# A change to a kernel

A Trainium2 kernel in Tile. Each change is traced through the code before it is run; then its result is given, and at the end why.

## The inputs

From the reference program:

~~~python
D_MODEL = 1024
BATCH = 1
SEQ = 512
DEPTH = 1
DEC_BATCH = 8
DEC_SEQ = 4
PAST_LEN = 1024
PAGE_SIZE = 128
MIX_WIDTH = D_MODEL
HEAD_DIM = 64
RWKV_WIDTH = MIX_WIDTH // 2
RWKV_HEADS = RWKV_WIDTH // HEAD_DIM
ATTN_WIDTH = MIX_WIDTH - RWKV_WIDTH
ATTN_HEADS = ATTN_WIDTH // HEAD_DIM
KV_HEADS = 2
GROUP = ATTN_HEADS // KV_HEADS
DECAY_LORA = 64
AAA_LORA = 64
GATE_LORA = 128
N_RW_COLS = 3 * RWKV_WIDTH + DECAY_LORA + AAA_LORA + GATE_LORA
N_IN_COLS = N_RW_COLS + ATTN_WIDTH + 2 * KV_HEADS * HEAD_DIM
LNX_EPS = 64e-5
WINDOW = 128
ATT_BLOCK = 128
ATTN_SCALE = HEAD_DIM ** -0.5
ROPE_THETA = 500000.0
ROT_DIM = HEAD_DIM // 4
N_META = 16
N_KEYS = 128
N_EXPERTS = N_KEYS * N_KEYS
PEER_HEADS = 8
PEER_TOPK = 16
D_KEY = 256
D_HALF = D_KEY // 2
PEER_BLOCK = 256
NORM_EPS = 1e-5
NEG_INF = -1e30
F32 = jnp.float32
kernel_name = 'hymba_rwkv7_swa_sink_peer_step'
~~~

The reference program's inputs, by name, type and shape:

~~~text
x_prompt: float32 [1, 512, 1024]
x_sample: float32 [8, 4, 1024]
cache_k_win: float32 [1, 8, 128, 2, 64]
cache_v_win: float32 [1, 8, 128, 2, 64]
state_wkv: float32 [1, 8, 8, 64, 64]
state_shift: float32 [1, 8, 1024]
meta_tokens: float32 [16, 1024]
norm1_g: float32 [1, 1024]
w_in: float32 [1, 1024, 2560]
mu_shift: float32 [1, 1792]
w0: float32 [1, 512]
w_lora_w2: float32 [1, 64, 512]
a0: float32 [1, 512]
w_lora_a2: float32 [1, 64, 512]
w_lora_g2: float32 [1, 128, 512]
k_k: float32 [1, 512]
k_a: float32 [1, 512]
r_k: float32 [1, 8, 64]
lnx_w: float32 [1, 512]
lnx_b: float32 [1, 512]
attn_sinks: float32 [1, 8]
w_out: float32 [1, 1024, 1024]
norm2_g: float32 [1, 1024]
w_query: float32 [1, 1024, 2048]
sub_keys: float32 [1, 2, 128, 128]
expert_u: float32 [1, 16384, 1024]
expert_v: float32 [1, 16384, 1024]
final_norm_g: float32 [1024]
~~~

## The kernel

This version passes the check below. Parts that the changes do not touch are left out, as marked.

~~~python
from contextlib import ExitStack
import itertools
import numpy as np
import concourse.bass as bass
import concourse.tile as tile
from concourse import mybir
from concourse._compat import with_exitstack
F32 = mybir.dt.float32
I32 = mybir.dt.int32
U32 = mybir.dt.uint32
AF = mybir.ActivationFunctionType
OP = mybir.AluOpType
AX = mybir.AxisListType
PSUM = bass.MemoryType.PSUM
D = 1024
NM = 16
W = 128
NB = 8
NS = 4
HD = 64
NEG = -1e30
DECAY = float(np.exp(-0.5))
SP = 57
NT = 4
GAT = 6
NC = 568
NA = 256
LAG = 2
WST = 3
UV = 5
AHEAD = 280
RATE_G = 0.8
RATE_D = 2.4
RATE_H = 1.6
LATE = 2
GA = 6
_EARLY = set("m14 pa bt kt AR RW Bn Kn Vn g dx".split())
EARLY = 14
XB = 4
HB = 4
CONSTS = 5
ORD = [12, 13, 4, 5, 6, 7, 0, 1, 2, 3, 8, 9, 10, 11, 14, 15, 16, 17, 18, 19]
BF16 = mybir.dt.bfloat16
F32R = mybir.dt.float32r
def _constants():
    s = np.arange(128)[:, None]
    t = np.arange(128)[None, :]
    lev = np.stack([((t >> k) & 1 == 1) & ((s >> k) & 1 == 0) & (t >> (k + 1) == s >> (k + 1)) for k in range(6)], 1)
    ak = np.stack([-1.0 * (s < t), 1.0 * (s <= t)], 1)
    seq = np.full(128, -1)
    for b in range(NB):
        seq[5 * b:5 * b + 4] = b
    same = (seq[:, None] == seq[None, :]) & (seq[:, None] >= 0)
    spm = np.stack([-1.0 * (same & (s < t)), 1.0 * (same & (s <= t))], 1)[:, :, :40]
    sel = (seq[:, None] == np.arange(8)[None, :]).astype(np.float32)
    q = np.arange(128)[:, None]
    kk = np.arange(256)[None, :]
    m1 = np.where((q + 128 - kk >= 0) & (q + 128 - kk < W), 0.0, NEG)
    k0 = np.arange(144)[None, :]
    m0 = np.where((q + 16 - k0 >= 0) & (q + 16 - k0 < W), 0.0, NEG)
    b32, s32 = np.arange(32) // 4, np.arange(32) % 4
    cb, cw = np.arange(1024) // 128, np.arange(1024) % 128
    ok = (b32[:, None] == cb[None, :]) & (cw[None, :] >= s32[:, None] + 1)
    nk = (b32[:, None] == b32[None, :]) & (s32[None, :] <= s32[:, None])
    ms = np.where(np.concatenate([ok, nk], 1), 0.0, NEG)
    ms = np.tile(ms, (4, 1))
    pos = np.zeros((128, 6))
    for i in range(4):
        pos[:, i] = NM + 128 * i + np.arange(128)
    pos[:32, 4] = 1024 + s32
    pos[:16, 5] = np.arange(16)
    inv = (np.float32(500000.0) ** (-np.arange(0, 16, 2, dtype=np.float32) / np.float32(16))).astype(np.float32)
    ang = pos.astype(np.float32)[:, :, None] * inv
    rope = np.stack([np.cos(ang), np.sin(ang)], 2).astype(np.float32)
    iota16 = np.tile(np.arange(16), (128, 1))
    first = np.tile([0, 16, 32, 40, 48, 52, 56, 60] + list(range(64, 72)), (128, 1))
    hb = (np.arange(128) // 64)
    rks = np.zeros((128, 4, 8))
    for blk in range(4):
        rks[np.arange(128), blk, 2 * blk + hb] = 1.0
    bones = (hb[:, None] == hb[None, :]).astype(np.float32)
    parts = dict(lev=lev, ak=ak, spm=spm, sel=sel, m1=m1, rope=rope, iota16=iota16, first=first,
                 rks=rks, bones=bones, ms=ms, m0=m0, ident=np.eye(128), iota=np.tile(np.arange(128), (128, 1)))
    off, cols = {}, []
    n = 0
    for k, v in parts.items():
        v = np.asarray(v, np.float32)
        off[k] = (n, v.shape[1:])
        cols.append(v.reshape(128, -1))
        n += cols[-1].shape[1]
    return np.ascontiguousarray(np.concatenate(cols, 1)), off
_CONST, _OFF = _constants()
_MSO = _OFF["ms"][0]
def bc(ap, shape):
    return ap.to_broadcast(shape)
@with_exitstack
def hymba_step(ctx, tc, x_prompt, x_sample, cache_k, cache_v, state_wkv, state_shift, meta, norm1_g, w_in, mu, w0,
               w2, a0, a2, g2, k_k, k_a, r_k, lnx_w, lnx_b, sinks, w_out, norm2_g, w_query, sub_keys, eu, ev,
               fin_g, const, y_p, y_s, kw_p, vw_p, wkv_p, sh_p, kw_s, vw_s, wkv_s, sh_s):
    nc = tc.nc
    A, G, T, DM = nc.scalar, nc.gpsimd, nc.tensor, nc.sync
    marks = []
    class V:
        def __getattr__(self, name):
            def op(*args, **kw):
                r = getattr(nc.vector, name)(*args, **kw)
                marks.append(r.ins)
                return r
            return op
    V = V()
    uid = [0]
    def _t(pool, tag, bufs, shape, dt=F32):
        uid[0] += 1
        return pool.tile(list(shape), dt, tag=tag, name=f"{tag}_{uid[0]}", bufs=bufs)
    dr = ctx.enter_context(tc.tile_pool(name="dr", bufs=1, space=bass.MemoryType.DRAM))
    mscr = dr.tile([20, 128, NC], F32, name="mscr")
    hscr = dr.tile([NT, 128, D], F32, name="hscr")
    xscr = dr.tile([NT, 128, D], F32, name="xscr")
    hscr_s = dr.tile([32, D], F32, name="hscr_s")
    xscr_s = dr.tile([32, D], F32, name="xscr_s")
    sscr = dr.tile([32, 16, 128], F32, name="sscr")
    lscr = dr.tile([4, 128, 4, 128], F32, name="lscr")
    yscr = dr.tile([128, 8, 128], F32, name="yscr")
    gscr = dr.tile([16, 128, 128, 8], F32, name="gscr")
    gscr2 = dr.tile([128, 4, 128, 8], F32, name="gscr2")
    p0 = ctx.enter_context(tc.tile_pool(name="p0", bufs=1))
    fr = ctx.enter_context(ExitStack())
    cp = fr.enter_context(tc.tile_pool(name="cp", bufs=1))
    def small(n, kind, dt=F32):
        return _t(p0, "s" + kind, 4 if kind in "ABR" else 9 if kind == "C" else 7, [128, 8], dt)[:, 0:n]
    def gat(shape=(128, D)):
        return _t(p0, "gat", GAT, shape)
    def px2():
        return _t(p0, "x2", 1, [128, D])
    def ph2():
        return _t(p0, "h2", 1, [128, D])
    ident = p0.tile([128, 128], F32, name="ident")
    DM.dma_start(ident, const[:, _OFF["ident"][0]:_OFF["ident"][0] + 128])
    cst = cp.tile([128, _MSO], F32, name="cst")
    def C(name):
        o, shp = _OFF[name]
        n = int(np.prod(shp))
        a = cst[:, o:o + n]
        if len(shp) == 2:
            a = a.rearrange("p (a b) -> p a b", b=shp[1])
        elif len(shp) == 3:
            a = a.rearrange("p (a b c) -> p a b c", b=shp[1], c=shp[2])
        return a
    def transpose(out, in_):
        k = in_.shape[0]
        if in_.shape[1] == 128 and len(in_.shape) == 2:
            T.transpose(out, in_, ident[:k, :k])
        else:
            T.matmul(out, in_, ident[:k, :k], start=True, stop=True)
    few = p0.tile([128, 4], F32, name="few")
    epsn, epsg, half3, one = (few[:, i:i + 1] for i in range(4))
    for t, x in ((epsn, 1e-5), (epsg, 64e-5), (half3, 1.5), (one, 1.0)):
        V.memset(t, x)
    def rms(x, out, rows, g, kind="D", junk=None):
        ss, v, y, a = (small(1, kind)[:rows] for _ in range(4))
        A.activation(out if junk is None else junk, x, AF.Square, accum_out=ss)
        A.activation(y, ss, AF.Sqrt, scale=1.0 / D, bias=epsn[:rows])
        A.activation(v, ss, AF.Identity, scale=1.0 / D, bias=epsn[:rows])
        V.reciprocal(y, y)
        A.activation(a, y, AF.Square)
        A.mul(a, a, v)
        A.activation(a, a, AF.Identity, scale=-0.5, bias=half3[:rows])
        A.mul(y, y, a)
        V.scalar_tensor_tensor(out, x, y, g[:rows], OP.mult, OP.mult)
    hB = [[_t(p0, *(("gat", GAT) if 2 * g + x < GAT else ("x2", 1)), [128, 3, NC + 2 - NA], F32R) for x in range(2)]
          for g in range(3)]
    def project(blk, wt, ws, p, h, n, own, o, c0):
        DM.dma_start(wt, w_in[0][:, blk * 128:(blk + 1) * 128].rearrange("(k p) c -> p k c", p=128))
        wH, wL = ws
        A.copy(wH, wt)
        V.tensor_tensor(wL, wt, wH.bitcast(F32), OP.subtract)
        for k in range(8):
            H, L = h(k)
            for w, x in ((wH, H), (wH, L), (wL, H)):
                T.matmul(p[:, 0:n], w[:, k, :], x, start=(k == 0 and x is H and w is wH), stop=(k == 7 and w is wL))
        if blk < 14:
            A.mul(own[:, 0:n - 1], p[:, 1:n], om_c[:, blk:blk + 1])
            V.scalar_tensor_tensor(o[:, 0:n - 1], p[:, 0:n - 1], mu_c[:, blk:blk + 1], own[:, 0:n - 1], OP.mult, OP.add)
        else:
            A.copy(o[:, 0:n - 1], p[:, 1:n])
        DM.dma_start(mscr[blk][:, c0:c0 + n - 1], o[:, 0:n - 1])
    bones = C("bones")
    iota16, first = p0.tile([128, 16], F32, name="iota16"), p0.tile([128, 16], F32, name="first")
    for t, c in ((iota16, "iota16"), (first, "first")):
        DM.dma_start(t, const[:, _OFF[c][0]:_OFF[c][0] + 16])
    er = fr.enter_context(tc.tile_pool(name="er", bufs=1, side="right"))
    pe = fr.enter_context(tc.tile_pool(name="pe", bufs=1, space=PSUM, side="right"))
    def st(tag, bufs, shape, dt=F32):
        return _t(er if tag in _EARLY else sb, tag, bufs, shape, dt)
    def ax(shape):
        return st("ax", 3, shape)
    def dx(shape):
        return st("dx", 3, shape)
    side, due = [], [0.0]
    def beside(n):
        due[0] += n
        while side and due[0] >= 1.0:
            due[0] -= 1.0
            if next(side[0], None) is None:
                side.pop(0)
        due[0] = min(due[0], 1.0)
    def pA():
        return _t(pe, "pA", 1, [128, 512])
    def pB():
        return _t(pp, "pB", 2, [128, 512])
    def pC():
        return _t(pp, "pC", 2, [128, 512])
    def pD():
        return _t(pp, "pD", 2, [128, 512])
    def pQ():
        return _t(pe, "pQ", 1, [128, 512])
    def h_transposed(h, rows, put, ps):
        for half in range(2):
            p = ps().rearrange("p (a b) -> p a b", a=4)
            for j in range(4):
                k = 4 * half + j
                transpose(p[:, j, 0:rows], h[:rows, k * 128:(k + 1) * 128])
            put(half, p)
    Sst = cp.tile([128, 4, 64], F32, name="Sst")
    Sbd = cp.tile([128, 4, 2, 64], F32, name="Sbd")
    V.memset(Sbd, 0.0)
    def rwkv_prep(c0, n, more=None):
        special, meta_ = n == 40, n == 16
        e = n + 1
        room = [dx([128, D]) for _ in range(3)] if meta_ else None
        scratch = [st("gn", 2, [128, 512]) for _ in range(2)] if meta_ else None
        used = [0]
        pP = pQ if meta_ else pA
        m = room[2][:, 768:992].rearrange("p (a b) -> p a b", b=16) if meta_ else st("m14", 1, [128, 14, 128])[:, :, 0:n]
        for k0, k1 in ((12, 14), (0, 12)) if more else ((0, 14),):
            DM.dma_start(m[:, k0:k1], mscr[k0:k1, :, c0:c0 + n].rearrange("k p c -> p k c"))
        def pat():
            if not meta_:
                return st("pa", 6, [128, 4, 129])
            used[0] += 68
            return scratch[0][:, used[0] - 68:used[0]].rearrange("p (a b) -> p a b", b=17)
        def pa(n_=n):
            return pat()[:, :, 0:n_]
        th = m[0:64, 12, :]
        A.activation(th, th, AF.Tanh)
        if not meta_:
            gT = m[:, 13, :]
            A.activation(gT, gT, AF.Sigmoid)
        pw = pP().rearrange("p (a b) -> p a b", a=4)
        pz = (more or pP)().rearrange("p (a b) -> p a b", a=4)
        for b in range(4):
            T.matmul(pw[:, b, 0:n], lora[0:64, b * 128:(b + 1) * 128], th, start=True, stop=True)
            T.matmul(pz[:, b, 0:n], lora[64:128, b * 128:(b + 1) * 128], m[64:128, 12, :], start=True, stop=True)
        sgt = pat()
        sg = sgt.rearrange("p a b -> p (a b)")[:, 0:4 * e].rearrange("p (a b) -> p a b", a=4)
        G.memset(sg[:, :, 0:1], 0.0)
        a = pa()
        for b in range(4):
            A.activation(sg[:, b, 1:e], pw[:, b, 0:n], AF.Sigmoid, bias=w0_c[:, b:b + 1])
            A.activation(a[:, b, :], pz[:, b, 0:n], AF.Sigmoid, bias=a0_c[:, b:b + 1])
        if special:
            V.memset(sg[:, :, 5:41:5], 0.0)
        cst_ = pat()
        cs = cst_.rearrange("p a b -> p (a b)")[:, 0:4 * e].rearrange("p (a b) -> p a b", a=4)
        for b in range(4):
            V.tensor_tensor_scan(cs[:, b, :], d0s[:, 0:e] if special else bc(one, [128, e]), sg[:, b, :], 0.0, OP.mult, OP.add)
        E1 = pa(e)
        E2 = cs
        if n == 128:
            mid = small(4, "A")
            V.tensor_copy(mid, cs[:, :, 64])
            V.tensor_tensor(cs, cs, bc(mid.unsqueeze(2), [128, 4, e]), OP.subtract)
        A.activation(E1, cs, AF.Exp, scale=-DECAY)
        A.activation(E2, cs, AF.Exp, scale=DECAY)
        xr, xk, xv = m[:, 0:4, :], m[:, 4:8, :], m[:, 8:12, :]
        def bch(c):
            return bc(c.unsqueeze(2), [128, 4, n])
        kk = pa()
        G.tensor_tensor(kk, xk, bch(kk_c), OP.mult)
        sqt = pat()
        sq = sqt.rearrange("p a b -> p (a b)")[:, 0:4 * n].rearrange("p (a b) -> p a b", a=4)
        G.tensor_tensor(sq, kk, kk, OP.mult)
        pss = pP()
        T.matmul(pss[:, 0:4 * n], bones, sq.rearrange("p a b -> p (a b)"), start=True, stop=True)
        A.activation(sq.rearrange("p a b -> p (a b)"), pss[:, 0:4 * n], AF.Sqrt)
        V.tensor_scalar(sq, sq, 1e-12, None, OP.max)
        V.reciprocal(sq, sq)
        V.tensor_tensor(kk, kk, sq, OP.mult)
        if meta_:
            bt, kt = (room[2][:, o:o + 64].rearrange("p (a b) -> p a b", b=n) for o in (512, 576))
            AR = room[2][:, 640:768].rearrange("p (a c b) -> p a c b", a=4, c=2)
        else:
            bt = st("bt", 1, [128, 4, 128])[:, :, 0:n]
            kt = st("kt", 1, [128, 4, 128])[:, :, 0:n]
            if special:
                own = ax([128, D])
                AR = own[:, 672:992].rearrange("p (a c b) -> p a c b", a=4, c=2)
            else:
                AR = st("AR", 1, [128, 4, 2, 128])
        V.scalar_tensor_tensor(kt, a, -1.0, bch(ka_c), OP.add, OP.mult)
        V.scalar_tensor_tensor(kt, kt, 1.0, xk, OP.add, OP.mult)
        if not meta_:
            rk = pa()
            G.tensor_tensor(rk, xr, kt, OP.mult)
        G.tensor_tensor(bt, kk, a, OP.mult)
        V.tensor_tensor(AR[:, :, 0, :], kk, E1[:, :, 0:n], OP.mult)
        G.tensor_tensor(AR[:, :, 1, :], xr, E1[:, :, 1:e], OP.mult)
        V.tensor_tensor(bt, bt, E2[:, :, 1:e], OP.mult)
        V.tensor_tensor(kt, kt, E2[:, :, 1:e], OP.mult)
        bon = gn = None
        if not meta_:
            pbn = pP()
            for b in range(4):
                T.matmul(pbn[:n, 0:8], rk[:, b, :], rksel[:, b, :], start=(b == 0), stop=(b == 3))
            bon = small(8, "B")
            V.tensor_copy(bon[:n], pbn[:n, 0:8])
        if special:
            RW = st("h2T", 1, [128, 2, 8, 64])
            Bn, Kn, Vn, gn = (st(x, 2 if x == "sco0" else 1, [128, 512]) for x in ("sco0", "sco0", "ce", "sco1"))
        elif meta_:
            RW = room[0].rearrange("p (c h d) -> p c h d", c=2, h=8)
            Bn, Kn, Vn = room[1][:, 0:512], room[1][:, 512:1024], room[2][:, 0:512]
        else:
            RW = st("RW", 1, [128, 2, 8, 64])
            Bn, Kn, Vn, gn = (st(x, 1, [128, 512]) for x in ("Bn", "Kn", "Vn", "g"))
        for src, dst in ((AR[:, :, 0, :], None), (bt, Bn), (kt, Kn), (xv, Vn)):
            p = pP()
            for b in range(4):
                transpose(p[:n, b * 128:(b + 1) * 128], src[:, b, :])
            if dst is None:
                A.mul(RW[:n, 1], p[:n].rearrange("p (h d) -> p h d", h=8), -1.0)
            else:
                A.copy(dst[:n], p[:n])
        if not meta_:
            p = pP()
            T.matmul(p[:n, :], gT, g2s, start=True, stop=True)
            A.copy(gn[:n], p[:n])
        if special:
            ends = st("endS", 1, [128, 4, 8])
            V.tensor_copy(ends, E1[:, :, 4:40:5])
        else:
            ends = small(8, "A").rearrange("p (a b) -> p a b", b=2)
            V.tensor_copy(ends[:, :, 0:1], E1[:, :, n:e])
            V.tensor_copy(ends[:, :, 1:2], E2[:, :, 0:1])
        return dict(n=n, own=scratch[1] if meta_ else own if special else None, AR=AR, bt=bt, kt=kt, RW=RW, Bn=Bn, Kn=Kn, Vn=Vn, bon=bon, g=gn, ends=ends)
    def wkv_local(r):
        n, AR, bt, kt, RW = r["n"], r["AR"], r["bt"], r["kt"], r["RW"]
        Bn, Kn, Vn = r["Bn"], r["Kn"], r["Vn"]
        special, meta_ = n == 40, n == 16
        pL = pC if meta_ else pB
        count = {}
        def lt(tag, bufs, *shape):
            if not meta_:
                return st(tag, bufs, [128, *shape, 128])[..., 0:n]
            count[tag] = count.get(tag, -1) + 1
            o = 64 * (dict(LT=0, XT=2, XP=4, AK=6)[tag] + count[tag] % bufs)
            x = r["own"][:, o:o + 64]
            return x.rearrange("p (a b) -> p a b", b=n) if len(shape) == 1 else x.rearrange("p (a c b) -> p a c b", c=2, b=n)
        lev = C("lev")
        m_ak = C("spm")[:n] if special else C("ak")[:n, :, 0:n]
        if special:
            ys = ax([128, D])
            Yl = ys[:, 0:512].rearrange("p (a b) -> p a b", b=64)
        elif not meta_:
            Yl = st("Yl", 1, [128, 8, 64])
        LT, RB, X = [], [], []
        for hg in range(2):
            LTa = lt("LT", 2, 4)
            if special:
                RBT = ys[:, 512 + 160 * hg:672 + 160 * hg].rearrange("p (a b) -> p a b", b=n)
            elif not meta_:
                RBT = st("RB", 2, [128, 4, 128])
            for hb in range(2):
                pb = 64 * hb
                AK = lt("AK", 1, 2, 2)
                pb_ = pL()[:, 0:4 * n].rearrange("p (a b c) -> p a b c", a=2, b=2)
                pk_ = pL()[:, 0:4 * n].rearrange("p (a b c) -> p a b c", a=2, b=2)
                for bl in range(2):
                    blk = 2 * hg + bl
                    rhs = AR[pb:pb + 64, blk]
                    T.matmul(pb_[:n, bl].rearrange("p a n -> p (a n)"), bt[pb:pb + 64, blk, :], rhs, start=True, stop=True)
                    T.matmul(pk_[:n, bl].rearrange("p a n -> p (a n)"), kt[pb:pb + 64, blk, :], rhs, start=True, stop=True)
                V.tensor_tensor(LTa[:n, hb:4:2, :], pb_[:n, :, 0, :], bc(m_ak[:, 0:1, :], [n, 2, n]), OP.mult)
                if not meta_:
                    V.tensor_tensor(RBT[:n, hb:4:2, :], pb_[:n, :, 1, :], bc(m_ak[:, 1:2, :], [n, 2, n]), OP.mult)
                V.tensor_tensor(AK[:n], pk_[:n], bc(m_ak.unsqueeze(1), [n, 2, 2, n]), OP.mult)
                pr = pL()[:, 0:256].rearrange("p (a b c) -> p a b c", a=2, b=2)
                for c in range(1 if meta_ else 2):
                    for bl in range(2):
                        h = 4 * hg + 2 * bl + hb
                        T.matmul(pr[:n, c, bl, :], AK[:n, bl, c, :], Vn[:n, 64 * h:64 * h + 64], start=True, stop=True)
                hs = slice(4 * hg + hb, 4 * hg + hb + 3, 2)
                A.copy(RW[:n, 0, hs, :], pr[:n, 0])
                if not meta_:
                    A.copy(Yl[:n, hs, :], pr[:n, 1])
            LT.append(LTa)
            if not meta_:
                RB.append(RBT)
        def part(x, k, c):
            if n % 2 ** (k + 1):
                return x.unsqueeze(2)
            return x.rearrange("p q (b c w) -> p q b c w", c=2, w=2 ** k)[:, :, :, c, :]
        def put_level(k, hg, src):
            if k == 5 and n == 128:
                for g in range(2):
                    A.copy(X[hg][64 * g:64 * g + 32, :, 64 * g + 32:64 * g + 64], src[64 * g:64 * g + 32, :, g, :])
                return
            o = part(X[hg][:n], k, 1)
            V.copy_predicated(o, bc(part(lev[:n, k:k + 1, 0:n].bitcast(U32), k, 1), list(o.shape)), src)
        def some(k):
            m = n if n % 2 ** (k + 1) else n // 2
            w = n if m == n else 2 ** k
            return pL()[:n, 0:4 * m].rearrange("p (q b w) -> p q b w", q=4, w=w)
        def q4():
            return pL()[:, 0:4 * n].rearrange("p (a b) -> p a b", a=4)
        for hg in range(2):
            XT = lt("XT", 2, 4)
            A.copy(XT[:n], bc(ident[:n, 0:n].unsqueeze(1), [n, 4, n]))
            X.append(XT)
            put_level(0, hg, part(LT[hg][:n], 0, 1))
        for k in range(1, 4 if meta_ else 6):
            xs = []
            for hg in range(2):
                pX = q4()
                for q in range(4):
                    transpose(pX[:n, q, :], X[hg][:n, q, :])
                XP = lt("XP", 2, 4)
                A.copy(XP[:n], pX[:n])
                xs.append(XP)
            for hg in range(2):
                pP, o = some(k), part(xs[hg][:n], k, 0)
                for q in range(4):
                    T.matmul(pP[:, q], LT[hg][:n, q, :], o[:, q], start=True, stop=True)
                A.copy(o, pP)
            for hg in range(2):
                pQ, x = some(k), part(X[hg][:n], k, 1)
                for q in range(4):
                    T.matmul(pQ[:, q], xs[hg][:n, q, :], x[:, q], start=True, stop=True)
                put_level(k, hg, pQ)
        if n == 128:
            xs = []
            for hg in range(2):
                pX = q4()
                for q in range(4):
                    transpose(pX[:, q, :], X[hg][:, q, :])
                XP = st("XP", 2, [128, 4, 128])
                A.copy(XP[0:64, :, 0:64], pX[0:64, :, 0:64])
                xs.append(XP)
            for hg in range(2):
                pP = pL()
                for q in range(4):
                    T.matmul(pP[64:128, 64 * q:64 * q + 64], LT[hg][0:64, q, 64:128], xs[hg][0:64, q, 0:64], start=True,
                             stop=True)
                A.copy(xs[hg][64:128, :, 0:64], pP[64:128, 0:256].rearrange("p (a b) -> p a b", a=4))
            for hg in range(2):
                pQ = pL()
                for q in range(4):
                    T.matmul(pQ[0:64, 64 * q:64 * q + 64], xs[hg][64:128, q, 0:64], X[hg][64:128, q, 64:128], start=True,
                             stop=True)
                A.copy(X[hg][0:64, :, 64:128], pQ[0:64, 0:256].rearrange("p (a b) -> p a b", a=4))
        if meta_:
            for hg in range(2):
                pW = pL()[:, 0:256].rearrange("p (a b) -> p a b", a=4)
                for q in range(4):
                    T.matmul(pW[:n, q, :], X[hg][:n, q, :], RW[:n, 0, 4 * hg + q, :], start=True, stop=True)
                A.copy(RW[:n, 0, 4 * hg:4 * hg + 4, :], pW[:n])
            return None
        out = dict(Yl=Yl, RB=RB)
        if special:
            sx = r["own"]
            W2T = sx[:, 512:512 + 4 * n].rearrange("p (a b) -> p a b", a=4)
            for hg in range(2):
                pW = pL()[:, 0:2 * n].rearrange("p (a b) -> p a b", a=2)
                for q in range(4):
                    pb = 64 * (q % 2)
                    T.matmul(pW[pb:pb + 64, q // 2, :], RW[:n, 1, 4 * hg + q, :], X[hg][:n, q, :], start=True, stop=True)
                A.copy(W2T[:, 2 * hg:2 * hg + 2, :], pW)
            out.update(W2T=W2T, U=sx[:, 0:512])
        for hg in range(2):
            pW = pL().rearrange("p (a b) -> p a b", a=4)
            for q in range(4):
                T.matmul(pW[:n, q, :], X[hg][:n, q, :], RW[:n, :, 4 * hg + q, :], start=True, stop=True)
            A.copy(RW[:n, :, 4 * hg:4 * hg + 4, :], pW[:n].rearrange("p a (c d) -> p c a d", c=2))
        if special:
            return out
        R2T = st("R2T", 1, [128, 4, 128])
        for hg in range(2):
            pR = pL()[:, 0:256].rearrange("p (a b) -> p a b", a=2)
# ... lines 489 to 493 left out
        for blk in range(4):
            for hb in range(2):
                h = 2 * blk + hb
                hc = slice(64 * h, 64 * h + 64)
                o = pS[64 * hb:64 * hb + 64, 64 * blk:64 * blk + 64]
                T.matmul(o, Kn[:, hc], Vn[:, hc], start=True, stop=False)
                T.matmul(o, Bn[:, hc], RW[:, 0, h, :], start=False, stop=True)
        Sl = st("Sl", 1, [128, 4, 64])
        A.copy(Sl, pS[:, 0:256].rearrange("p (a b) -> p a b", a=4))
        M = st("M", 1, [128, 4, 128])
        pM = pL().rearrange("p (a b) -> p a b", a=4)
        for blk in range(4):
            T.matmul(pM[:, blk, :], RW[:, 1, 2 * blk:2 * blk + 2, :].rearrange("p a b -> p (a b)"), Bn[:, 128 * blk:128 * blk + 128], start=True,
                     stop=True)
        V.tensor_tensor(M, pM, bc(bones.unsqueeze(1), [128, 4, 128]), OP.mult)
        G.tensor_tensor(M, M, bc(ident.unsqueeze(1), [128, 4, 128]), OP.add)
        for hg in range(2):
            pY = pL()[:, 0:256].rearrange("p (a b) -> p a b", a=4)
# ... lines 512 to 517 left out
    def gn_out(r, y, ycat):
# ... lines 519 to 524 left out
        V.tensor_tensor(y3, y3, bc(mn.unsqueeze(2), [n, 8, 64]), OP.subtract)
        sq = st("gn", 2, [128, 8, 64])[:n]
        A.activation(sq, y3, AF.Square)
        vs = small(8, "C")[:n]
        V.tensor_reduce(vs, sq, AX.X, OP.add)
        rs, a = small(8, "C")[:n], small(8, "C")[:n]
        A.activation(rs, vs, AF.Sqrt, scale=1.0 / HD, bias=epsg[:n])
        V.tensor_scalar(vs, vs, 1.0 / HD, epsg[:n], OP.mult, OP.add)
        V.reciprocal(rs, rs)
        V.tensor_tensor(a, rs, rs, OP.mult)
        V.scalar_tensor_tensor(a, a, -0.5, vs, OP.mult, OP.mult)
# ... lines 536 to 539 left out
        G.tensor_tensor(yf, yf, lnb[:n], OP.add)
        G.tensor_tensor(sq, r["Vn"][:n].rearrange("p (h d) -> p h d", h=8), bc(r["bon"][:n].unsqueeze(2), [n, 8, 64]),
                        OP.mult)
        V.tensor_tensor(y3, y3, sq, OP.add)
        V.tensor_tensor(ycat[:n, 0:512], yf, r["g"][:n], OP.mult)
    def wkv_chain(r, l, ycat):
        ends = r["ends"]
        S0 = st("S0", 1, [128, 4, 64])
        V.tensor_tensor(S0, Sst, bc(ends[:, :, 1:2], [128, 4, 64]), OP.mult)
        for hb in range(2):
            pb = 64 * hb
            A.copy(Sbd[pb:pb + 64, :, hb, :], S0[pb:pb + 64])
        pC_ = pC()[:, 0:256].rearrange("p (a b) -> p a b", a=4)
        for blk in range(4):
# ... lines 554 to 560 left out
        Y = st("gn", 2, [128, 512])
        V.tensor_tensor(Y, pY, l["Yl"].rearrange("p a b -> p (a b)"), OP.add)
        gn_out(r, Y, ycat)
    def meta_state(r):
        n = r["n"]
        pm = pC()
        for blk in range(4):
            for hb in range(2):
                h = 2 * blk + hb
                hc = slice(64 * h, 64 * h + 64)
                o = pm[64 * hb:64 * hb + 64, 64 * blk:64 * blk + 64]
                T.matmul(o, r["Bn"][:n, hc], r["RW"][:n, 0, h, :], start=True, stop=False)
                T.matmul(o, r["Kn"][:n, hc], r["Vn"][:n, hc], start=False, stop=True)
        V.tensor_tensor(Sst, pm[:, 0:256].rearrange("p (a b) -> p a b", a=4), bc(r["ends"][:, :, 0:1], [128, 4, 64]),
                        OP.mult)
    def sample_s0():
        s0 = [dx((128, 2, 512)) for _ in range(2)]
        s0T = [s0[b // 2][:, b % 2, :] for b in range(4)]
        for b in range(NB):
            s0i = st("gn", 2, [64, 512])
            DM.dma_start(s0i.rearrange("p (h j) -> p h j", h=8), state_wkv[0, b].rearrange("h i j -> i h j"))
            p = pC()
            for blk in range(4):
                transpose(p[:, 64 * blk:64 * blk + 64], s0i[:, 128 * blk:128 * blk + 128])
            for q in range(2):
                A.copy(s0[q][:, :, 64 * b:64 * b + 64], p[:, 128 * q:128 * q + 128].rearrange("p (a i) -> p a i", a=2))
        return s0T
    def sample_state(r, l, s0T):
        n = r["n"]
        Bn, Kn, Vn, RW, AR, ends = r["Bn"], r["Kn"], r["Vn"], r["RW"], r["AR"], r["ends"]
        Yl, RB = l["Yl"], l["RB"]
        sel = C("sel")
        def of_state(x):
            p = pC()[:, 0:160].rearrange("p (a n) -> p a n", a=4)
            for blk in range(4):
                for hb in range(2):
                    ps = slice(64 * hb, 64 * hb + 64)
                    for b in range(NB):
                        ns = slice(5 * b, 5 * b + 5)
                        T.matmul(p[ps, blk, ns], s0T[blk][ps, 64 * b:64 * b + 64], x[ps, blk, ns], start=True, stop=True)
            o = st("PT", 2, [128, 4, 40])
            A.copy(o, p)
            return o
        U = l["U"]
# ... lines 605 to 611 left out
        for blk in range(4):
            cs = slice(128 * blk, 128 * blk + 128)
            T.matmul(pY[:n, cs], yT[:, blk, :], ident, start=(blk == 0), stop=False, skip_group_check=True)
        for h in range(8):
            hc = slice(64 * h, 64 * h + 64)
# ... lines 617 to 619 left out
        for blk in range(4):
            pS = pC()
            for hb in range(2):
                h = 2 * blk + hb
                pb = 64 * hb
                hc = slice(64 * h, 64 * h + 64)
                uv = st("wst", WST, [128, 2, 512])
                for x, (eng, src) in enumerate(((V, U), (G, Vn))):
                    eng.tensor_tensor(uv[:n, x].rearrange("p (b i) -> p b i", b=8), bc(src[:n, hc].unsqueeze(1), [n, 8, 64]),
                                    bc(sel[:n, 0:8].unsqueeze(2), [n, 8, 64]), OP.mult)
                T.matmul(pS[pb:pb + 64, :], Bn[:n, hc], uv[:n, 0], start=True, stop=False)
                T.matmul(pS[pb:pb + 64, :], Kn[:n, hc], uv[:n, 1], start=False, stop=True)
# ... lines 632 to 634 left out
            for half in range(2):
# ... lines 636 to 639 left out
                A.copy(sn, p[0:64].rearrange("p (b c) -> p b c", b=4))
                for hb in range(2):
                    DM.dma_start(wkv_s[0, 4 * half:4 * half + 4, 2 * blk + hb].rearrange("b i j -> i b j"),
                                 sn[:, :, 64 * hb:64 * hb + 64])
        ycat = st("PT", 2, [128, 512])
        gn_out(r, yf, ycat)
        return ycat
    kTA = cp.tile([128, 2, 16 + 512], F32, name="kTA")
    vms = cp.tile([16, 128], F32, name="vms")
    def qkv_nat(qk, rows, ti):
# ... lines 650 to 659 left out
        x = z[:, 0:640].rearrange("p (h d) -> p h d", d=64)[:, :, 0:16].rearrange("p h (a b) -> p h a b", a=2)
        rp = C("rope")
        co = bc(rp[:rows, ti, 0, :].unsqueeze(1), [rows, 10, 8])
        si = bc(rp[:rows, ti, 1, :].unsqueeze(1), [rows, 10, 8])
        uw = st("rope", 1, [128, 2, 10, 2, 8])[:rows]
        u, w = uw[:, 0], uw[:, 1]
        for a in range(2):
# ... lines 667 to 672 left out
    def softmax(S, rows, nk, nh, sk):
        mx = small(nh, "D")[:rows]
        V.tensor_reduce(mx, S, AX.X, OP.max)
        V.tensor_tensor(mx, mx, sk, OP.max)
        nm = small(nh, "D")[:rows]
        V.tensor_scalar(nm, mx, -1.0, None, OP.mult)
# ... lines 679 to 685 left out
        rd = small(nh, "D")[:rows]
        V.reciprocal(rd, su)
        return rd
    def attend_prompt(i, z, zprev, ycat):
# ... lines 690 to 699 left out
        k0 = 0 if i == 0 else 16 + 128 * (i - 1)
        mask = C("m1")
        if i == 0:
            mask = dx([128, 144])
            DM.dma_start(mask, const[:, _OFF["m0"][0]:_OFF["m0"][0] + 144])
        for g in range(2):
            S = ax([128, 4, 256])[:, :, 0:nk]
# ... lines 707 to 718 left out
            for hp in range(2):
                PT = st("PT", 2, [128, 2, 2, 128])
# ... lines 721 to 744 left out
    def attend_sample(zs, yT):
# ... lines 746 to 766 left out
        for g in range(2):
            for hl in range(4):
                h = 4 * g + hl
                T.matmul(pq_[64 * g:64 * g + 64, 32 * hl:32 * hl + 32], zs[0:32, 64 * h:64 * h + 64], ident[0:32, 0:32],
                         start=True, stop=True)
        qT = st("qT", 1, [128, 128])
# ... lines 773 to 775 left out
        for g in range(2):
            pb = 64 * g
            S = ax([128, 1, 1056])
# ... lines 779 to 787 left out
            for half in range(2):
# ... lines 789 to 792 left out
                PT = st("PT", 2, [128, 512])
# ... lines 794 to 800 left out
            PT = st("PT", 2, [32, 128])
            A.copy(PT, p[0:32, 0:128])
            T.matmul(pO[:, 0:64], PT, zs[0:32, 704 + 64 * g:768 + 64 * g], start=False, stop=True)
            O = st("so", 2, [128, 64])
            V.tensor_scalar(O, pO[:, 0:64], rd, None, OP.mult)
            po = pC()
            idv = ident.rearrange("p (a b t) -> p a b t", a=2, b=2)
            for par in range(2):
                T.matmul(po[64 * par:64 * par + 64, 0:64], O, idv[:, :, par, :], start=True, stop=True)
            A.copy(yT[:, 4 + 2 * g:6 + 2 * g, :], po[:, 0:64].rearrange("p (a t) -> p a t", a=2))
    def weights(w, nb):
        wt = st("wst", WST, [128, 8, 128])
        DM.dma_start(wt, w[0][:, nb * 128:(nb + 1) * 128].rearrange("(k p) c -> p k c", p=128))
        return wt
    def top16(src, vals, idx):
        V.max(vals[:, 0:8], src)
        V.max_index(idx[:, 0:8], vals[:, 0:8], src)
        V.match_replace(src, vals[:, 0:8], src, -3.0e38)
        V.max(vals[:, 8:16], src)
        V.max_index(idx[:, 8:16], vals[:, 8:16], src)
    held = []
# ... lines 822 to 851 left out
            def put(half, p):
                A.copy(h2T[:, 4 * half:4 * half + 4, c0:c0 + rows], p[:, :, 0:rows])
# ... lines 854 to 881 left out
    def front_tile(kind, shape, dt=F32):
        return st(*dict(vals=("vals", 2), idx=("idxu", 1), top=("top", 1), sel=("sel", 1), sm=("hl", 4), cand=("cand", 2),
                        eq=("ce", 1), d1=("d1", 1))[kind], shape, dt)
    def two_heads(*args):
        steps = head_steps(*args)
        while True:
            try:
                next(steps)
            except StopIteration as e:
                return e.value
    def head_steps(sc, dst, tile_, held=None):
        n = 2 if held is None else 4
        if held:
            idx, top, sel = held
        else:
            idx, top, sel = tile_("idx", [128, n, 2, 16], U32), tile_("top", [128, n, 16]), tile_("sel", [128, n, 16], U32)
        h0 = 2 if held else 0
        vals = tile_("vals", [128, 2, 2, 16])
# ... lines 900 to 908 left out
        for h in range(2):
            top16(cand[:, h, :], top[:, h0 + h, :], sel[:, h0 + h, :])
        yield True
        if held == []:
            return idx, top, sel
        def sm(dt=F32):
            return tile_("sm", [128, n, 16], dt)
        idf = idx.bitcast(F32)
        A.copy(idf, idx)
        pf = sm()
        A.copy(pf, sel)
        m = sm()
        V.tensor_scalar(m, pf, 32.0, 8.0, OP.is_ge, OP.mult)
# ... lines 922 to 926 left out
        V.tensor_scalar(mu_, m, -1.0, 15.0, OP.mult, OP.add)
        V.tensor_tensor(sel, sel, mu_, OP.bitwise_and)
        bf = mu_.bitcast(F32)
        V.tensor_copy(bf, sel)
        d1 = tile_("d1", [128, n, 16])
        G.tensor_copy(d1[:, :, 0:1], idf[:, :, 0, 0:1])
# ... lines 933 to 937 left out
        else:
            res = [sm(), sm()]
        for r, tab, pos, op, val in ((res[0], first, pf, OP.is_le, d1), (res[1], iota16, bf, OP.is_equal, idf[:, :, 1, :])):
            for h in range(0, n, 2):
                eq = tile_("eq", full)
# ... lines 943 to 952 left out
        V.tensor_reduce(su, gate, AX.X, OP.add)
        V.reciprocal(rd, su)
        V.tensor_tensor(gate, gate, bc(rd.unsqueeze(2), [128, n, 16]), OP.mult)
    def experts(h2, ei, gate, nk, acc, fresh):
        pre = _t(p0, "pre", 1, [128, 128])
        def rows(w, use):
            held = []
            for k in range(nk):
                r = gat()
                G.indirect_dma_start(out=r, out_offset=None, in_=w[0],
                                     in_offset=bass.IndirectOffsetOnAxis(ap=ei[:, k:k + 1], axis=0))
                held.append((k, r))
                if len(held) > LAG:
                    use(*held.pop(0))
                yield True
            for x in held:
                use(*x)
        def dot(k, u):
            V.tensor_tensor_reduce(out=u, in0=u, in1=h2, scale=1.0, scalar=0.0, op0=OP.mult, op1=OP.add,
                                   accum_out=pre[:, k:k + 1])
# ... lines 973 to 977 left out
        def add(k, v):
            if k == 0 and fresh:
                V.tensor_scalar(acc, v, act[:, 0:1], None, OP.mult)
            else:
                V.scalar_tensor_tensor(acc, v, act[:, k:k + 1], acc, OP.mult, OP.add)
        yield from rows(ev, add)
    def finish(x2, y, rows, dst, gf, kind="F"):
        rms(x2[:rows], y[:rows], rows, gf, kind)
        DM.dma_start(dst, y[:rows])
    def final_g(t):
        G.dma_start(t, fin_g.partition_broadcast(128))
        return t
# ... lines 990 to 994 left out
        def mk():
            box.append(px2())
            return box[0]
# ... lines 998 to 1007 left out
    def tile_experts(i, ei, ga, h2, x2=None):
        def mk():
            if x2 is None:
                box.append(px2())
                G.dma_start(box[0], xscr[i])
            return box[0]
        box = [] if x2 is None else [x2]
        yield from experts(h2, ei, ga, 128, mk, False)
        finish(box[0], gat(), 128, y_p[0, 128 * i:128 * i + 128, :], final_g(gat()))
    def load_qk(c0, n):
        qk = st("qk6", 1, [128, 6, 128])[:, :, 0:n]
        DM.dma_start(qk, mscr[14:20, :, c0:c0 + n].rearrange("k p c -> p k c"))
        return qk
    def sample_qk():
        t = load_qk(0, 40)
        qk = st("PT", 2, [128, 6, 32])
        for j in range(6):
            A.copy(qk[:, j, :].rearrange("p (b s) -> p b s", s=4),
                   t[:, j, :].rearrange("p (b f) -> p b f", f=5)[:, :, 0:4])
        return qk
    def place(c):
        return _t(p0, "ei" + c, 1, [128, 128], I32), _t(p0, "ga" + c, 1, [128, 128])
# ... lines 1030 to 1032 left out
    def ycat(i):
        if i not in ycats:
            ycats[i] = ax([128, D])
        return ycats[i]
    locals_ = {}
    def local(i):
        r = preps.pop(i, None) or rwkv_prep(SP - 1 + 128 * i, 128)
        locals_[i] = r, wkv_local(r)
    def recur(i):
        local(i)
        wkv_chain(*locals_[i], ycat(i))
    def attend(i):
        z = zs[i] = qkv_nat(load_qk(SP - 1 + 128 * i, 128), 128, i)
        if i == 3:
            DM.dma_start(kw_p[0, 0].rearrange("w g d -> w (g d)"), z[:, 512:640])
            DM.dma_start(vw_p[0, 0].rearrange("w g d -> w (g d)"), z[:, 704:832])
        attend_prompt(i, z, zs.get(i - 1), ycat(i))
    def rest(i, places):
        yT = dx([128, 8, 128])
        def put(half, p):
            A.copy(yT[:, 4 * half:4 * half + 4, :], p)
        h_transposed(ycats[i], 128, put, pC)
        it = [(yT, 128, x_prompt[0, 128 * i:128 * i + 128, :], xscr[i] if i else px2(), hscr[i] if i else None, places)]
        if i == 1:
            it.insert(0, (yTs, 32, x_sample.rearrange("b s d -> (b s) d"), xscr_s, hscr_s, sscr))
        mix_and_retrieve(it)
    preps = {}
    rksel = cp.tile([128, 4, 8], F32, name="rksel")
    lora = cp.tile([128, 512], F32, name="lora")
    g2s = cp.tile([128, 512], F32, name="g2s")
    lnw = cp.tile([128, 512], F32, name="lnw")
    lnb = cp.tile([128, 512], F32, name="lnb")
    snk = cp.tile([128, 8], F32, name="snk")
    snks = cp.tile([128, 2], F32, name="snks")
    skT = p0.tile([128, 2, 128], F32, name="skT")
    d0s = cp.tile([128, SP], F32, name="d0s")
    with ExitStack() as px:
        pj = px.enter_context(tc.tile_pool(name="pj", bufs=1))
        pq = px.enter_context(tc.tile_pool(name="pq", bufs=1, space=PSUM))
        def jps(tag="ps", bufs=6):
            return _t(pq, tag, bufs, [128, 512])
        def jx():
            return _t(pj, "x", XB, [128, D])
        g1 = pj.tile([128, D], F32, name="g1")
# ... lines 1077 to 1083 left out
        vec = pj.tile([30, 128], F32, name="vec")
# ... lines 1085 to 1089 left out
        vecs = cp.tile([128, 30], F32, name="vecs")
        A.copy(vecs, pv[:, 0:30])
        om_c = cp.tile([128, 14], F32, name="om_c")
        V.tensor_scalar(om_c, vecs[:, 0:14], -1.0, 1.0, OP.mult, OP.add)
        mu_c, w0_c, a0_c, kk_c, ka_c = vecs[:, 0:14], vecs[:, 14:18], vecs[:, 18:22], vecs[:, 22:26], vecs[:, 26:30]
        hA = [pj.tile([128, 8, NA], F32R, name=f"hA{x}") for x in "HL"]
        zero = pj.tile([128, 8, 1], F32, name="zero")
# ... lines 1097 to 1099 left out
        def transposed(h, half, rows):
            p = jps().rearrange("p (a b) -> p a b", a=4)
            for j in range(4):
                k = 4 * half + j
                transpose(p[:, j, 0:rows], h[:rows, k * 128:(k + 1) * 128])
            return p
        def put(src, dst):
            A.copy(dst[0], src)
            V.tensor_tensor(dst[1], src, dst[0].bitcast(F32), OP.subtract)
        def put_tile(i):
# ... lines 1110 to 1116 left out
            for half in range(2):
                p = transposed(h, half, 128)
                n = min(128, NA - c0)
                if n > 0:
                    put(p[:, :, 0:n], [t[:, 4 * half:4 * half + 4, c0:c0 + n] for t in hA])
                o = max(0, NA - 1 - c0)
                for g in range(3):
                    k0, k1 = max(3 * g, 4 * half), min(3 * g + 3, 4 * half + 4)
                    if o < 128 and k0 < k1:
                        c = c0 + o - NA + 1
# ... lines 1127 to 1140 left out
        def parameters():
            DM.dma_start(cst, const[:, 0:_MSO])
            rkr = pj.tile([4, 128], F32, name="rkr")
# ... lines 1144 to 1175 left out
    sb = fr.enter_context(tc.tile_pool(name="sb", bufs=1, reuse_waits="tile"))
    pp = fr.enter_context(tc.tile_pool(name="pp", bufs=1, space=PSUM, reuse_waits="tile"))
    def meta_wkv():
        r = rwkv_prep(40, 16)
        wkv_local(r)
        meta_state(r)
    def meta_keys():
        zM = qkv_nat(load_qk(40, 16), 16, 5)
        DM.dma_start(vms, zM[:, 704:832])
        pk = pC()
        for v_ in range(2):
            transpose(pk[:, 64 * v_:64 * v_ + 16], zM[:, 512 + 64 * v_:640 + 64 * v_])
        A.copy(kTA[:, :, 0:16], pk[:, 0:128].rearrange("p (a b) -> p a b", a=2)[:, :, 0:16])
    ycats[0] = ax([128, D])
    def sample_wkv():
        s0T = sample_s0()
        r = rwkv_prep(0, 40)
        l = wkv_local(r)
        ycS = sample_state(r, l, s0T)
        p = pC().rearrange("p (a b) -> p a b", a=4)
        for j in range(4):
            transpose(p[:, j, 0:40], ycS[0:40, 128 * j:128 * j + 128])
        for j in range(4):
            A.copy(yTs[:, j, :].rearrange("p (b s) -> p b s", s=4),
                   p[:, j, 0:40].rearrange("p (b f) -> p b f", f=5)[:, :, 0:4])
    def project_rest():
        n = NC + 2 - NA
        for blk in range(20):
            wt = st("h2T", 1, [128, 8, 128])
            ws = [st("wst", WST, [128, 8, 128], F32R),
                  st("wst", WST, [128, 8, 128], F32R) if blk % 2 else _t(p0, "h2", 1, [128, 8, 128], F32R)]
            project(blk, wt, ws, pD(), lambda k: [t[:, k % 3, :] for t in hB[k // 3]], n, st("ce", 1, [128, n]),
                    st("sco0", 2, [128, n]), NA - 1)
    yTs = st("yTs", 1, [128, 8, 32])
    gather_mark = []
    def first_gathers():
        side.append(tile_experts(0, *pl0, *held))
        gather_mark.append(len(marks))
    def sample_heads():
        sc = st("sco0", 2, [128, 4, 128])
        for kg in range(4):
            DM.dma_start(sc[32 * kg:32 * kg + 32], sscr[:, 4 * kg:4 * kg + 4, :])
        two_heads(sc, [x[:, 0:32] for x in plS], front_tile)
        side.append(sample_experts())
# ... lines 1220 to 1240 left out
    def put(half, p):
        A.copy(yT3[:, 4 * half:4 * half + 4, :], p)
# ... lines 1243 to 1251 left out
    def sel_transposed(i, ps, x):
        p = ps()
        for c in range(3):
            T.transpose(p[:, 128 * c:128 * c + 128], dsel[i][c], ident)
        A.copy(x, p[:, 0:384].rearrange("p (a b) -> p a b", a=3))
        return [x[:, c] for c in range(3)]
    def one_hot_table():
        iot = dt_("aL", 2, [128, 128])
        DM.dma_start(iot, const[:, _OFF["iota"][0]:_OFF["iota"][0] + 128])
        its = dt_("vL", 2, [128, 128, 8], BF16)
        A.copy(its, bc(iot.unsqueeze(2), [128, 128, 8]))
        return its, iot
    def gates(its, sel, ps, put):
        i1T, i2T, gaT = sel
        its, iot = its
        ib = dt_("aH", 2, [128, 2, 128], BF16)
# ... lines 1268 to 1288 left out
    ND = 256
    dn = ctx.enter_context(tc.tile_pool(name="dn", bufs=1, reuse_waits="tile"))
    dp = ctx.enter_context(tc.tile_pool(name="dp", bufs=1, space=PSUM, reuse_waits="tile"))
    def dt_(tag, bufs, shape, dt=F32):
        return _t(dn, tag, bufs, shape, dt)
    def dps():
        return _t(dp, "w", 4, [128, 512])
    hH = dn.tile([128, 8, ND], F32R, name="dhH")
    hL = dn.tile([128, 8, ND], F32R, name="dhL")
    for i in range(2):
        hn = dt_("uv", UV, [128, 2, D])[:, 0]
        DM.dma_start(hn, hscr[1 + i])
        for half in range(2):
            p = dps().rearrange("p (a b) -> p a b", a=4)
            for j in range(4):
                k = 4 * half + j
                T.transpose(p[:, j, :], hn[:, 128 * k:128 * k + 128], ident)
            o = hH[:, 4 * half:4 * half + 4, 128 * i:128 * i + 128]
            A.copy(o, p)
            V.tensor_tensor(hL[:, 4 * half:4 * half + 4, 128 * i:128 * i + 128], p, o.bitcast(F32), OP.subtract)
    acc = [dp.tile([128, 2, ND], F32, name=f"acc{c}", bufs=1) for c in range(4)]
    euv = eu[0].rearrange("(i j) d -> i j d", j=128)
    evv = ev[0].rearrange("(i j) d -> i j d", j=128)
    def block_in(j):
# ... lines 1313 to 1318 left out
        for half in range(2):
            p = dps().rearrange("p (a b) -> p a b", a=4)
            for q in range(4):
                k = 4 * half + q
                T.transpose(p[:, q, :], un[:, 128 * k:128 * k + 128], ident)
            ks = slice(4 * half, 4 * half + 4)
            A.copy(uH[:, ks, :], p)
# ... lines 1326 to 1346 left out
    def block_v(j, x):
        vH, vL, aH, aL = x
        for d in range(8):
            o = acc[d // 2][:, d % 2, :]
            ds_ = slice(128 * d, 128 * d + 128)
            T.matmul(o, vH[:, ds_], aH, start=(j == 0 and d % 2 == 0), stop=False, skip_group_check=True)
            T.matmul(o, vH[:, ds_], aL, start=False, stop=False, skip_group_check=True)
            T.matmul(o, vL[:, ds_], aH, start=False, stop=(j == 127), skip_group_check=True)
    gA, gB = dt_("gA", 1, [128, 32, 128]), dn.tile([128, 64, 128], F32, name="gB")
    sg = [None]
    def stage(t, p):
        if t % 16 == 0:
            sg[0] = dt_("uv", UV, [128, 16, 16, 8])
        A.copy(sg[0][:, :, t % 16:t % 16 + 4, :], p.rearrange("p (t g j) -> p g t j", t=4, j=8))
        if t % 16 == 12:
            DM.dma_start(gscr[:, :, t - 12:t + 4, :].rearrange("g p t j -> p g (t j)"),
                         sg[0].rearrange("p g t j -> p g (t j)"))
    def keep(t, p):
        if t % 64 == 0:
            sg[0] = dt_("uv", UV, [128, 4, 64, 8])
        pv = p.rearrange("p (t j) -> p j t", t=4)
        A.copy(gA[:, :, t:t + 4], pv[:, 0:32])
        A.copy(gB[:, :, t:t + 4], pv[:, 32:96])
        A.copy(sg[0][:, :, t % 64:t % 64 + 4, :], p.rearrange("p (t g j) -> p g t j", t=4, j=8)[:, 12:16])
        if t % 64 == 60:
            DM.dma_start(gscr2[:, :, t - 60:t + 4, :], sg[0])
    def late_tile(kind, shape, dt=F32):
        return dt_("l" + kind, 4 if kind == "sm" else 2 if kind in ("vals", "cand") else 1, shape, dt)
# ... lines 1375 to 1381 left out
        def weights_of():
            while todo and len(ready) < 2:
                w, n = todo.pop(0)
                wt = dt_("uv", UV, [128, 8, 256])
                DM.dma_start(wt, w[0][:, 256 * n:256 * n + 256].rearrange("(k p) c -> p k c", p=128))
                ready.append(wt)
            return ready.pop(0)
# ... lines 1389 to 1402 left out
        def put(half, p):
            A.copy(h2T[:, 4 * half:4 * half + 4, :], p)
# ... lines 1405 to 1422 left out
    def late_heads():
        half = None
        for g in range(4):
            if g == 2:
                side.append(tile_experts(3, *pl1, held[0]))
            sc = dt_("lsc", 1, [128, 4, 128])
            DM.dma_start(sc, lscr[g])
            half = yield from head_steps(sc, [x[:, 32 * (g & 2):32 * (g & 2) + 64] for x in pl1], late_tile, half if g % 2 else [])
            yield True
        coming[0] = False
# ... lines 1433 to 1435 left out
    more = late()
# ... lines 1437 to 1442 left out
    more = late_heads()
    gl = {}
    def gate_of(j):
        if j % 8 == 0:
            gl[0] = dt_("gl", 2, [128, 128, 8])
            DM.dma_start(gl[0], gscr[j // 8])
        if j == 44:
            gl[1] = dt_("gA", 1, [128, 4, 128, 8])
            DM.dma_start(gl[1], gscr2)
        own = gA[:, j, :] if j < 32 else gB[:, j - 32, :] if j < 96 else gl[1][:, (j - 96) // 8, :, j % 8]
        return gl[0][:, :, j % 8], own
# ... lines 1454 to 1470 left out
    for i in range(2):
# ... lines 1472 to 1474 left out
        for half in range(2):
            p = dps()
            for q in range(4):
                k = 4 * half + q
                T.transpose(p[:, 128 * q:128 * q + 128], oT[:, k, 128 * i:128 * i + 128], ident)
            xs_ = x2[:, 512 * half:512 * half + 512]
            V.tensor_tensor(xs_, xs_, p, OP.add)
        finish(x2, y, 128, y_p[0, 128 * (i + 1):128 * (i + 1) + 128, :], gfd, "E")
    beside(1000)
_INS = ['x_prompt', 'x_sample', 'cache_k_win', 'cache_v_win', 'state_wkv', 'state_shift', 'meta_tokens', 'norm1_g',
        'w_in', 'mu_shift', 'w0', 'w_lora_w2', 'a0', 'w_lora_a2', 'w_lora_g2', 'k_k', 'k_a', 'r_k', 'lnx_w', 'lnx_b',
        'attn_sinks', 'w_out', 'norm2_g', 'w_query', 'sub_keys', 'expert_u', 'expert_v', 'final_norm_g']
_OUTS = [(1, 512, 1024), (8, 4, 1024), (1, 1, 128, 2, 64), (1, 1, 128, 2, 64), (1, 1, 8, 64, 64), (1, 1, 1024),
         (1, 8, 128, 2, 64), (1, 8, 128, 2, 64), (1, 8, 8, 64, 64), (1, 8, 1024)]
def kernel(**inputs):
# ... lines 1490 to 1493 left out
    for name in _INS:
        a = np.ascontiguousarray(inputs[name])
        arrays[f"in_{name}_dram"] = a
        args.append(nc.dram_tensor(f"in_{name}_dram", a.shape, mybir.dt.from_np(a.dtype), kind="ExternalInput").ap())
    arrays["in_const_dram"] = _CONST
    args.append(nc.dram_tensor("in_const_dram", _CONST.shape, F32, kind="ExternalInput").ap())
    for i, shape in enumerate(_OUTS):
        args.append(nc.dram_tensor(f"out_{i}_dram", shape, F32, kind="ExternalOutput").ap())
# ... lines 1502 to 1506 left out
~~~

## The check

Each version is built for the chip and then run in the instruction-level simulator with its race detector on. The run must end, and the outputs must be finite and agree with the reference within bounds. A version can fail by a data race, a semaphore race, a deadlock, NaN or inf, wrong values, a read of memory that it has not written, or a refusal by the build. The simulator fills memory that was never written with NaN and refuses most reads of bytes that still belong to an earlier tile. Tile gives a tile its slot at its first write; tiles of one tag take their slots in the order in which the code first writes them, while other ready work may be reordered; a deadlock over slots is found when the kernel is built.

## Change 1, to the kernel above

~~~diff
--- before.py
+++ after.py
@@ -79,7 +79,10 @@
     for blk in range(4):
         rks[np.arange(128), blk, 2 * blk + hb] = 1.0
     bones = (hb[:, None] == hb[None, :]).astype(np.float32)
-    parts = dict(lev=lev, ak=ak, spm=spm, sel=sel, m1=m1, rope=rope, iota16=iota16, first=first,
+    spread = np.zeros((128, 128))
+    for p in range(128):
+        spread[32 * np.arange(4) + 16 * (p // 64), p] = 1.0
+    parts = dict(spread=spread, lev=lev, ak=ak, spm=spm, sel=sel, m1=m1, rope=rope, iota16=iota16, first=first,
                  rks=rks, bones=bones, ms=ms, m0=m0, ident=np.eye(128), iota=np.tile(np.arange(128), (128, 1)))
     off, cols = {}, []
     n = 0
@@ -281,11 +284,16 @@
         sq = sqt.rearrange("p a b -> p (a b)")[:, 0:4 * n].rearrange("p (a b) -> p a b", a=4)
         G.tensor_tensor(sq, kk, kk, OP.mult)
         pss = pP()
-        T.matmul(pss[:, 0:4 * n], bones, sq.rearrange("p a b -> p (a b)"), start=True, stop=True)
-        A.activation(sq.rearrange("p a b -> p (a b)"), pss[:, 0:4 * n], AF.Sqrt)
-        V.tensor_scalar(sq, sq, 1e-12, None, OP.max)
-        V.reciprocal(sq, sq)
-        V.tensor_tensor(kk, kk, sq, OP.mult)
+        for b in range(4):
+            T.matmul(pss[32 * b:32 * b + 32, 0:n], bones[:, 48:80], sq[:, b, :], start=True, stop=True)
+        nrm = sq[:, 0, :]
+        A.activation(nrm, pss[:, 0:n], AF.Sqrt)
+        V.tensor_scalar(nrm, nrm, 1e-12, None, OP.max)
+        V.reciprocal(nrm, nrm)
+        pss = pP()[:, 0:4 * n].rearrange("p (a b) -> p a b", a=4)
+        for b in range(4):
+            T.matmul(pss[:, b, :], C("spread")[32 * b:32 * b + 32], nrm[32 * b:32 * b + 32], start=True, stop=True)
+        V.tensor_tensor(kk, kk, pss, OP.mult)
         if meta_:
             bt, kt = (room[2][:, o:o + 64].rearrange("p (a b) -> p a b", b=n) for o in (512, 576))
             AR = room[2][:, 640:768].rearrange("p (a c b) -> p a c b", a=4, c=2)
~~~

### Trace

1. The diff, hunk by hunk.
- Hunk 1 adds a [128,128] constant `spread` at the front of `parts`. Every offset in `_OFF` moves by 128, and `_MSO` and `cst` (pool `cp`) grow by 128 columns.
- Hunk 2, first part: one `bones` matmul becomes four, with lhsT `bones[:, 48:80]`, into partitions `32*b:32*b+32` of `pss` (tag `pA`, or `pQ` for `meta_`).
- Hunk 2, middle: Sqrt, max and reciprocal work on `nrm = sq[:, 0, :]`.
- Hunk 2, end: a second `pP()` tile takes four K=32 matmuls from `C("spread")` and `nrm`, and `kk` is multiplied by it out of PSUM.

2. Is `spread` loaded, and do the offsets follow? `cst` is `[128, _MSO]` and is filled by `DM.dma_start(cst, const[:, 0:_MSO])` in `parameters`. `spread` has offset 0 and shape (128,), so `C("spread")` is `cst[:, 0:128]`, inside that DMA. The printed readers of `const` (`ident`, `iota16`, `first`, `m0`, `iota`) all go through `_OFF`. The `ms` reader is in left-out lines. SBUF growth is 128 × 4 = 512 bytes per partition; the total cannot be formed from the printed lines.

3. What do the first four matmuls compute? `bones[k, c]` is 1 where `k//64 == c//64`. Columns 48..63 select rows 0..63 and columns 64..79 select rows 64..127. The output at partition 32b+j is therefore the sum of squares of block b, head-half 0 for j<16 and head-half 1 for j≥16.
- b=0: partitions 0..31, rhs `sq[:, 0, :]`.
- b=2: partitions 64..95.
- b=3: partitions 96..127.
Shapes are lhsT [128,32], rhs [128,n], out [32,n], with n = 128, 40 or 16. All 128 partitions × columns 0:n are written, which is exactly what `A.activation(nrm, pss[:, 0:n], AF.Sqrt)` reads.

4. Do these four conflict in their shared bank? All operands start at partition 0 with K=128, so they share one row tile and differ in column tile. The Trainium skill, page "PSUM — Partial Sum Buffer", quotes the vendor that different column tiles may use one bank at once on disjoint partitions. Each `start=True` clears bits only on its own quadrant, and nothing accumulates. The output starts 0, 32, 64 and 96 are the four listed tile positions. This group is clean.

5. Does `nrm` overwrite `sq[:, 0, :]` too early? The activation writes bytes that matmul b=0 reads, and it reads `pss`, which all four matmuls write. Tile tracks both the read-after-write and the write-after-read, so the activation follows the matmuls. `sq[:, 1:4]` has no later reader. After the reciprocal, `nrm[32b+j, t]` is 1/max(norm, 1e-12), finite.

6. Does `spread` put the factors back in the right place? For column p, rows `32*[0,1,2,3] + 16*(p//64)` are 1: rows 0, 32, 64, 96 for p<64 and rows 16, 48, 80, 112 for p≥64. For block b, `out[p, t] = Σ_j spread[32b+j, p] · nrm[32b+j, t]`.
- b=0, p=5: only row 0 is set, giving block 0, half 0.
- b=2, p=70: row 80 = 64+16, giving block 2, half 1.
- b=3, p=127: row 112 = 96+16, giving block 3, half 1.
These are the factors the old code applied to `kk[p, b, t]`. The other 31 rows are finite times zero. The arithmetic matches.

7. Does the second `pP()` block on its slot? `pA` and `pQ` have `bufs` 1. The first `pss` is last read by the activation. The second is first written by matmuls that read `nrm`, which comes after that activation, so the slot is free by then. The second is released by `V.tensor_tensor(kk, kk, pss, OP.mult)`, which needs only `kk` and the four matmuls. The next `pP()` (`pbn`, or the transposes for `meta_`) is written later in code order, and nothing that multiply needs waits on it. There is no cycle over the slot.

8. Is the final multiply legal? It has one PSUM input, one SBUF input and an SBUF output, on VectorE. The shapes are [128,4,n] on both sides. For n=128 the view spans 512 fp32, one whole bank, and all four column ranges are written before the read. It is legal. The removed block carried only Tile-made waits, which are rebuilt from the new accesses.

9. Which PE tiles do the second four matmuls use, and where do they write? The line is `T.matmul(pss[:, b, :], C("spread")[32 * b:32 * b + 32], nrm[32 * b:32 * b + 32], start=True, stop=True)`. Both operands start at partition 32b with K=32, so the row tile is (32b, 0). The output is 128 partitions, all four quadrants. For n=128:
- b=0: row tile 0, columns 0..127, bytes 0..511.
- b=1: row tile 32, columns 128..255, bytes 512..1023.
- b=3: row tile 96, columns 384..511, bytes 1536..2047.
For n=16 the columns are 0..15 up to 48..63. In every case the four writes land in one [128,512] fp32 tile, one 2 KiB bank, on the same quadrants, from four different row tiles.

10. Does anything keep those four apart in time? They write disjoint columns and read only `cst` and `nrm`, so no data dependency links them. All four become ready at the same moment, when `V.reciprocal(nrm, nrm)` ends. Two TensorE instructions get queue order only under Tile. The Trainium skill, page "TensorE: Matmul & The Clock Gate", states that matmuls start and end in program order, yet those on distinct row groups run concurrently, a few nanoseconds apart. Program order therefore does not separate their writes. The PSUM page named in step 4 states that two TensorE writes from different row tiles of one tiling mode into one bank × quadrant collide, with an error at four or more fp32 columns; here each has 16, 40 or 128. No line between b and b+1 adds a wait or a separate PSUM tile. This is a PSUM bank conflict.

11. Does the unchanged code contradict this? In `wkv_local`, row tiles 0 and 64 (`pb = 64 * hb`) take fresh `pL()` tiles inside the `hb` loop. In `of_state`, the row half `ps` and the output half `p[ps, ...]` move together, so different row tiles meet different quadrants. Neither has the new pattern of different rows into the same bank × quadrant.

12. Weighing. The values (steps 3, 6), the written ranges and the slots close. A build-time stop would come earlier: the 512 extra bytes, or an operand start at partition 96, which is among the listed tile positions. Neither shows as a fault in the printed lines, so both stay only possible. The conflict of step 10 follows from the addresses and is present in every call of `rwkv_prep`, on any schedule that issues the four ready matmuls together. The forecast is that the version builds and the race detector stops it at the second `spread` matmul of the first `rwkv_prep`, for a PSUM bank conflict between row tiles.

Verdict before the run: it fails with a data race (chance of passing: 14 in 100).

### Result

The version failed with a data race.

~~~text
PsumBankConflict: PSUM bank conflict (core 0): PE WRITE(pA_160_945) and the earlier PE WRITE(pA_160_945) both use PSUM bank 6, partitions 0-31, and nothing orders them: the earlier instruction is PE instruction #528 and engine PE is only synchronized with PE instructions through #505. PSUM collision: two Tensor Engine matmuls from different row tiles (stationary operands at SBUF partitions 0 and 32, tiling mode 32x128) write the same PSUM bank quadrant (partitions 0-127 and 0-127) without ordering. The PE array runs different row tiles of one tiling mode concurrently; on trn2 this is NRT error 1004 (PSUM_COLLISION) at 4 or more fp32 columns per matmul and silently wrong sums at 1-2 columns.
Prior Instruction I-946 :  PE Matmult wait:S[DVE_49]>=110 out=[dt.float32@pA_160_945_set:[[512, 128], [1, 128]]] in=[dt.float32@pa_158_935_set:[[516, 32], [1, 128]], dt.float32@cst_75_set:[[1784, 32], [1, 128]]] start_tensor_calc=True stop_tensor_calc=True tile_size=(32, 128) tile_position=(0, 0) 
Current Instruction I-947 :  PE Matmult out=[dt.float32@pA_160_945_set+128:[[512, 128], [1, 128]]] in=[dt.float32@pa_158_935_set+16512:[[516, 32], [1, 128]], dt.float32@cst_75_set+57088:[[1784, 32], [1, 128]]] start_tensor_calc=True stop_tensor_calc=True tile_size=(32, 128) tile_position=(32, 0) 
~~~

## Trying a fix

Step 10 already found this. `I-946` and `I-947` are the `spread` matmuls for b=0 and b=1, stationary at partitions 0 and 32, both into `pA_160_945`, bank 6. PE #528 is the unordered earlier one. Here each row tile is given its own PSUM tile, released before the next; `bufs` 1 supplies that.

~~~diff
--- before.py
+++ after.py
@@ -291,8 +291,8 @@
         V.tensor_scalar(nrm, nrm, 1e-12, None, OP.max)
         V.reciprocal(nrm, nrm)
-        pss = pP()[:, 0:4 * n].rearrange("p (a b) -> p a b", a=4)
         for b in range(4):
-            T.matmul(pss[:, b, :], C("spread")[32 * b:32 * b + 32], nrm[32 * b:32 * b + 32], start=True, stop=True)
-        V.tensor_tensor(kk, kk, pss, OP.mult)
+            pss = pP()[:, 0:n]
+            T.matmul(pss, C("spread")[32 * b:32 * b + 32], nrm[32 * b:32 * b + 32], start=True, stop=True)
+            V.tensor_tensor(kk[:, b, :], kk[:, b, :], pss, OP.mult)
         if meta_:
             bt, kt = (room[2][:, o:o + 64].rearrange("p (a b) -> p a b", b=n) for o in (512, 576))
~~~

Each matmul after the first must wait until the VectorE multiply has released the single `pA` or `pQ` slot, and that multiply waited for the earlier matmul, so no two row tiles meet in the bank. SBUF and PSUM totals stay the same. Three more VectorE instructions per `rwkv_prep` enter `marks`, whose left-out use could likely shift the schedule. A later collision or the bounds could still fail, but the arithmetic of trace steps 3 and 6 holds. Chance of passing: 83 in 100.

The patched version passed the check.

The run confirms that one PSUM tile per row tile, with `bufs` 1, clears the conflict; the patched version was not run on a chip. The patch cures the fault and keeps `spread`. It gives up the single multiply and any overlap of the four matmuls. "Released before the next" is not a need of row tiles in general: in separate banks they may overlap, and the one slot forces the wait.

## Why change 1 failed

The deciding rule comes from the Trainium skill, page "PSUM — Partial Sum Buffer": matmuls from different row tiles of one tiling mode must not write one bank × quadrant unsynchronised. Before the change, the one `bones` matmul with K=128 used a single row tile, so this step had no second row tile to keep apart.

A chip would be harmed: that page reports error 1004 from 4 fp32 columns up, and these writes have 128 (not run on a chip).

The trace in hindsight. Step 10 decided it, on the row tiles and single bank of step 9. Step 11 is true about `of_state`: hb=0 writes partitions 0-63 and hb=1 partitions 64-127 for every `blk`, so different row tiles meet different quadrants. The results settle step 12's doubts: the 512 extra bytes fitted and operands at partition 96 were built. The second `spread` matmul is the one that is stopped, as forecast; that n is 128 there the forecast did not say. The patched version keeps the matmuls of steps 3 and 4 and the factors of step 6, supporting them in the simulator. Step 2 rested partly on left-out lines, the `ms` reader.

To carry over. When a change slices both matmul operands at partitions 32b so that K is below 128, list each matmul's row tile beside the PSUM bank and quadrants it writes. Different row tiles of one tiling mode that write one bank × quadrant can collide even at disjoint columns unless a wait or an explicit drain orders them, and TensorE program order does not keep them apart.
